# A change to a kernel

A Trainium2 kernel in Tile for eight cores. Each change is traced through the code before it is run; then its result is given, and at the end why.

## The inputs

From the reference program:

~~~python
D_MODEL = 2048
BATCH = 1
SEQ = 256
DEPTH = 1
GRID_W = 64
CTX_LEN = 256
N_HEADS_ATTN = 16
HEAD_DIM = 64
D_ATTN = N_HEADS_ATTN * HEAD_DIM
D_MIX = D_MODEL
D_CONV = D_MIX - D_ATTN
N_CONV_GROUPS = 16
CONV_WIDTH = 3
WIN_H = 8
WIN_W = 16
ROW_BLOCK = 2
D_FF = 5632
ROPE_BASE = 10000.0
EPS = 1e-6
N_MOD = 9
SPLITS = (D_ATTN, 2 * D_ATTN, 3 * D_ATTN, 3 * D_ATTN + D_CONV, 3 * D_ATTN + 2 * D_CONV)
D_IN = 3 * D_ATTN + 3 * D_CONV
kernel_name = "hybrid_na_shortconv_macaron_dit_layer"
_drawn_inputs = setup_float32
def setup_float32(seed: int = 0) -> dict:
    key = jax.random.key(0)
    ks = jax.random.split(key, 24)
    f32 = jnp.float32
    L, D = DEPTH, D_MODEL
    def nrm(k, shape, s):
        return jax.random.normal(k, shape, f32) * s
    def gain(k, shape):
        return 1.0 + 0.05 * jax.random.normal(k, shape, f32)
    return {
        "x": nrm(ks[0], (BATCH, SEQ, D), 1.0),
        "c": nrm(ks[1], (BATCH, D), 1.0),
        "ctx": nrm(ks[2], (BATCH, CTX_LEN, D), 1.0),
        "c_ctx": nrm(ks[3], (D,), 1.0),
        "w_ada": nrm(ks[4], (L, D, N_MOD * D), 0.5 * D ** -0.5),
        "b_ada": nrm(ks[5], (L, N_MOD * D), 0.02),
        "ff1_norm": gain(ks[6], (L, D)),
        "ff1_w_in": nrm(ks[7], (L, D, 2 * D_FF), D ** -0.5),
        "ff1_w_out": nrm(ks[8], (L, D_FF, D), D_FF ** -0.5),
        "mix_norm": gain(ks[9], (L, D)),
        "w_in": nrm(ks[10], (L, D, D_IN), D ** -0.5),
        "q_norm": gain(ks[11], (L, HEAD_DIM)),
        "k_norm": gain(ks[12], (L, HEAD_DIM)),
        "rpb": nrm(ks[13], (L, N_HEADS_ATTN, 2 * WIN_H - 1, 2 * WIN_W - 1), 0.1),
        "conv_w": nrm(ks[14], (L, CONV_WIDTH, D_CONV), CONV_WIDTH ** -0.5),
        "conv_b": nrm(ks[15], (L, D_CONV), 0.02),
        "out_norm_attn": gain(ks[16], (L, D_ATTN)),
        "out_norm_conv": gain(ks[17], (L, D_CONV)),
        "w_out": nrm(ks[18], (L, D_MIX, D), D_MIX ** -0.5),
        "ff2_norm": gain(ks[19], (L, D)),
        "ff2_w_in": nrm(ks[20], (L, D, 2 * D_FF), D ** -0.5),
        "ff2_w_out": nrm(ks[21], (L, D_FF, D), D_FF ** -0.5),
    }
def setup_float32(seed=0):
    import zlib
    import numpy as np
    out = dict(_drawn_inputs(seed))
    spreads = {}
    factors = {'ff1_norm': 7.116,
     'mix_norm': 2.911,
     'q_norm': 8.0,
     'k_norm': 8.0,
     'rpb': 40.716,
     'conv_b': 64.0,
     'out_norm_attn': 25.79,
     'out_norm_conv': 25.75,
     'ff2_norm': 8.0}
    for name, (base, spread) in spreads.items():
        noise = np.random.default_rng([zlib.crc32(name.encode()), seed]).standard_normal(out[name].shape)
        drawn = base * np.exp(spread * noise) if base else spread * noise
        out[name] = __import__('jax').numpy.asarray(drawn.astype(out[name].dtype))
    for name, factor in factors.items():
        out[name] = (out[name] * factor).astype(out[name].dtype)
    return out
def setup_inputs():
    return {k: jnp.asarray(v).astype(jnp.bfloat16) for k, v in setup_float32(0).items()}
~~~

## The kernel

This version passes the check below. Parts that the changes do not touch are left out, as marked.

~~~python
import numpy as np
import ml_dtypes
import concourse.bass as bass
import concourse.tile as tile
from concourse import mybir
BF = mybir.dt.bfloat16
F32 = mybir.dt.float32
F16 = mybir.dt.float16
HS = 2.0 ** -6
ALU = mybir.AluOpType
ACT = mybir.ActivationFunctionType
AX = mybir.AxisListType
GROUPS = [list(range(8))]
D = 2048
EPS = 1e-6
# ... lines 16 to 28 left out
def _tables():
# ... lines 30 to 33 left out
    cs = np.concatenate([np.cos(ar), np.cos(ar), np.cos(ac), np.cos(ac)], 1)
# ... lines 35 to 38 left out
    kc = np.arange(64)
# ... lines 40 to 49 left out
def kernel(tc, ins, outs):
# ... lines 51 to 64 left out
    ):
        def T(shape, dt=F32, name=None, tag=None, pool=ap, **kw):
            return pool.tile(shape, dt, name=name, tag=tag or name, **kw)
        nbank = [0]
        rot = list(range(8))
        def PS(shape, dt=F32):
            b = rot[nbank[0] % len(rot)]
            nbank[0] += 1
            return pp.tile(shape, dt, name=f"bank{b}", tag=f"bank{b}")
# ... lines 74 to 106 left out
        for cc in range(2):
            nc.sync.dma_start(out=par[12 + 9 * cc:21 + 9 * cc, :], in_=bav[:, bass.ds(pid * 2 + cc, 1), :].rearrange("j c q -> j (c q)"))
        load_ada(0)
        for nm, r0, n in rows:
            nc.gpsimd.dma_start(out=par[r0:r0 + n, :], in_=ins[nm][0].rearrange("(r q) -> r q", q=128))
        nc.gpsimd.dma_start(out=par[8:11, :], in_=ins["conv_w"][0])
        eyf = T([128, 128], F32, "eyf", pool=cp)
        nc.gpsimd.dma_start(out=eyf[:], in_=eyef[:, :])
        w1v = ins["ff1_w_in"][0].rearrange("(k p) (s c) -> p k s c", p=128, s=2)
        w2v = ins["ff2_w_in"][0].rearrange("(k p) (s c) -> p k s c", p=128, s=2)
        def load_ffin(v, nm, ks, ts, after=None):
            for k in ks:
                t = wp.tile([128, 2, 704], BF, name=f"{nm}{k}", tag=f"ffin{k}")
                bulk(t[:], v[:, k, :, bass.ds(pid * 704, 704)], after=after)
                after = None
                ts.append(t)
# ... lines 123 to 138 left out
        def rsqrt(dst, src, scale, bias, shape, nm):
            m = shape[1]
            x = T(shape, F32, f"rqx{nm}")
            y = T(shape, F32, f"rqy{nm}")
            t = T(shape, F32, f"rqt{nm}")
            nc.vector.tensor_scalar(x[:], src, 256.0 * scale, 256.0 * bias, ALU.mult, ALU.add)
            nc.vector.tensor_scalar(t[:].bitcast(I32), x[:].bitcast(I32), 1, None, ALU.logical_shift_right)
            nc.vector.tensor_scalar(y[:].bitcast(I32), t[:].bitcast(I32), -1, 0x5F3759DF, ALU.mult, ALU.add)
            for off in (-3.0, -12.0):
                o = dst if off == -12.0 else y[:]
                if m <= 2:
                    for c in range(m):
                        nc.vector.scalar_tensor_tensor(t[:, c:c + 1], y[:, c:c + 1], y[:, c:c + 1], x[:, c:c + 1], ALU.mult, ALU.mult)
                else:
                    nc.vector.tensor_tensor(t[:], y[:], y[:], ALU.mult)
                    nc.vector.tensor_tensor(t[:], t[:], x[:], ALU.mult)
                nc.vector.scalar_tensor_tensor(o, t[:], off, y[:], ALU.add, ALU.mult)
# ... lines 156 to 162 left out
        def norm_b(xT, i, t):
            t16 = t[:].bitcast(F16)
            for g in range(2):
# ... lines 166 to 169 left out
                (nc.vector.tensor_copy if g else nc.scalar.copy)(xT[:, g * 8:(g + 1) * 8, i * 128:(i + 1) * 128], ps[:])
        xnT = T([128, 16, 256], F16, "xnT")
        cnT = T([128, 16, 256], F16, "cnT")
# ... lines 173 to 175 left out
        pps = PS([128, 32], BF)
        nc.tensor.transpose(pps[:, :30], par[:30, :], ident[:30, :30])
        pt = T([128, 32], F32, "pt", pool=cp)
        nc.vector.tensor_copy(pt[:, :30], pps[:, :30])
        pb1 = T([128, 18], F32, "pb1", pool=cp)
        nc.vector.tensor_scalar(pb1[:], pt[:, 12:30], 1.0, None, ALU.add)
        def ada_mm(j):
            ps = PS([128, 2, 2], F32)
# ... lines 184 to 187 left out
        def bias2(j, b=None):
            src = (pt[:, 12:30] if b is None else b[:]).rearrange("p (c j) -> p j c", c=2)[:, j]
            return src.unsqueeze(2).to_broadcast([128, 2, 2])
        def ada_scale(j, grow, dst, mul=1.0):
            ps = ada_mm(j)
            t = T([128, 2, 2], F32, f"adat{j}")
            nc.vector.tensor_tensor(t[:], ps[:], bias2(j, pb1), ALU.add)
            g = pt[:, grow:grow + 2].unsqueeze(2).to_broadcast([128, 2, 2])
            if mul != 1.0:
                nc.vector.scalar_tensor_tensor(dst, t[:], float(mul), g, ALU.mult, ALU.mult)
            else:
                nc.vector.tensor_tensor(dst, t[:], g, ALU.mult)
        def ada_shift(j, dst):
            ps = ada_mm(j)
            nc.vector.tensor_tensor(dst, ps[:], bias2(j), ALU.add)
        def ada_gate(j, dst, mul):
            ps = ada_mm(j)
            nc.vector.tensor_tensor(dst, ps[:], bias2(j), ALU.add)
            if mul != 1.0:
                nc.vector.tensor_scalar(dst, dst, mul, None, ALU.mult)
        def ag(out, in_, pat, stream=None, extra=()):
            pairs = [(out, in_, pat)] + list(extra)
            with tc.collective(replica_groups=GROUPS, shared_outs=[o for o, _, _ in pairs], sems=1, stream=stream) as cc:
                (recv,) = cc.sems
                n = 0
                for o, i, p in pairs:
                    n += cc.remote_dma_broadcast_einops(o, i, remote_sem=recv, repeat=p, sizes={"a": 4, "p": 16} if "(a p)" in p else None)
                cc.wait_inc(recv, n, acquire=[o for o, _, _ in pairs])
        def ag2(out, in_, out2, in2, mid=None):
            with tc.collective(replica_groups=GROUPS, shared_outs=[out, out2], sems=2) as cc:
                r0, r1 = cc.sems
                n0 = cc.remote_dma_broadcast_einops(out, in_, remote_sem=r0, repeat="R p f -> S p R f")
                if mid:
                    mid()
                n1 = cc.remote_dma_broadcast_einops(out2, in2, remote_sem=r1, repeat="R p f -> S p R f")
                cc.wait_inc(r0, n0, acquire=[out])
                cc.wait_inc(r1, n1, acquire=[out2])
        def a2a(out, in_, stream=None):
            with tc.collective(replica_groups=GROUPS, shared_outs=[out], sems=1, stream=stream) as cc:
                (recv,) = cc.sems
                n = cc.remote_dma_broadcast_einops(out, in_, remote_sem=recv, rearrange="R p S f -> S p R f")
                cc.wait_inc(recv, n, acquire=[out])
# ... lines 230 to 237 left out
        qkg = T([128, 2], BF, "qkg", pool=cp)
        for j, nm in enumerate(("q_norm", "k_norm")):
            for hh in range(2):
                nc.gpsimd.dma_start(out=qkg[hh * 64:(hh + 1) * 64, j:j + 1], in_=ins[nm][0].rearrange("(p o) -> p o", o=1))
        bias = T([128, 2, 2, 256], BF, "bias", pool=cp)
        rp = ins["rpb"]
        for qt in range(2):
            for h in range(2):
                for a in range(2):
                    off = h * 465 + (7 - (2 * qt + 1 - a)) * 31 + 15 - 63
                    src = bass.AP(rp[:].tensor, off, [[1, 64], [31, 4], [1, 64]])
                    nc.gpsimd.dma_start(out=bias[a * 64:(a + 1) * 64, qt, h, :].rearrange("p (r c) -> p r c", r=4), in_=src)
        def modulate_k(dst, src, mods, k, v):
            g, b = mods[:, k // 2, k % 2, v:v + 1], mods[:, k // 2, k % 2, 2 + v:3 + v]
            if k % 2:
                return nc.scalar.activation(dst, src, ACT.Identity, bias=b, scale=g)
            return nc.vector.tensor_scalar(dst, src, g, b, ALU.mult, ALU.add)
# ... lines 255 to 258 left out
        hidx = T([128, 6, 256], F16, "hidx")
        hidc = T([128, 6, 256], F16, "hidc")
        nc.vector.memset(hidx[64:128, 5, :], 0.0)
        nc.vector.memset(hidc[64:128, 5, :], 0.0)
        def silu_to(src, n, nm, p=128):
            t = T([128, n], F32, nm, tag={"s5x": "s50", "s5c": "s51"}.get(nm, nm))
            nc.scalar.activation(t[:p], src, ACT.Silu)
            return t
        def swiglu(dst, s, lo, hi):
            nc.vector.scalar_tensor_tensor(dst[0:64], lo, HS, s[0:64], ALU.mult, ALU.mult)
            if hi is not None:
                nc.vector.scalar_tensor_tensor(dst[64:128], hi, HS, s[64:128], ALU.mult, ALU.mult)
        nbank[0] = 0
        banks = [PS([128, 512], F32) for _ in range(6)]
# ... lines 273 to 277 left out
        load_ffin(w1v, "w1_", range(4, 5), w1, after=m1_here)
        ct = [T([128, 2048], BF, f"ct{i}", tag=f"rcv{i}") for i in range(2)]
        bulk(ct[0][:], ins["ctx"][0, 0:128, :])
        load_ffin(w1v, "w1_", range(5, 8), w1)
        bulk(ct[1][:], ins["ctx"][0, 128:256, :])
        load_ffin(w1v, "w1_", range(8, 16), w1)
        xs = T([128, 2, 256], BF, "xs")
        csd = T([128, 2, 256], BF, "csd")
        nc.sync.dma_start(out=xs[:], in_=ins["x"][0].rearrange("(t p) c -> p t c", p=128)[:, :, bass.ds(pid * 256, 256)])
        nc.sync.dma_start(out=csd[:], in_=ins["ctx"][0].rearrange("(t p) c -> p t c", p=128)[:, :, bass.ds(pid * 256, 256)])
# ... lines 288 to 290 left out
        w1o = [wp.tile([128, 2, 2048], BF, name=f"w1o{i}", tag=f"wq{i}") for i in range(2)] + w1o
# ... lines 292 to 294 left out
        wo = wp.tile([128, 16, 256], BF, name="wo", tag="wo")
# ... lines 296 to 299 left out
        wmix = [wp.tile([128, 16, 2, 128], BF, name=f"wmix{i}", tag=f"wm{i}") for i in range(3)]
# ... lines 301 to 305 left out
        for k in range(16):
# ... lines 307 to 313 left out
            for i in range(5):
                nc.tensor.matmul(banks[i][:, 0:256], lhsT=lhs_in(w1, k, i), rhs=hx[:, k, :], start=(k == 0), stop=(k == 15), skip_group_check=True)
                nc.tensor.matmul(banks[i][:, 256:512], lhsT=lhs_in(w1, k, 5 + i), rhs=hx[:, k, :], start=False, stop=(k == 15), skip_group_check=True)
            nc.tensor.matmul(banks[5][:, 0:256], lhsT=lhs_in(w1, k, 10), rhs=hx[:, k, :], start=(k == 0), stop=(k == 15), skip_group_check=True)
# ... lines 318 to 327 left out
        class FFIn:
            def __init__(self, w, h, n, nm):
                self.w, self.h, self.n, self.nm = w, h, n, nm
                ps = PS([128, n], F32)
# ... lines 332 to 335 left out
            def pair(self, i, dst, dst5):
                n = self.n
                ps = PS([128, 2, n], F32)
# ... lines 339 to 342 left out
                swiglu(dst, s, self.prev, ps[0:64, 1, :])
# ... lines 344 to 347 left out
        for i in range(5):
            ffc.pair(i, hidc[:, i, :], hidc[:, 5, :])
        class FF2In:
            def __init__(self, w, h, n, nm):
                self.w, self.h, self.n, self.nm = w, h, n, nm
                ps = PS([128, n + 1], F32)
# ... lines 354 to 356 left out
            def begin(self, rb):
                n, self.rb, ps = self.n, rb, self.ps0
                bi = T([128, 1], F32, f"ffb5{self.nm}")
                nc.scalar.copy(bi[:], ps[:, n:n + 1])
                t = T([128, n], F32, f"fft5{self.nm}", tag="cgs")
                nc.vector.tensor_tensor(t[:], ps[:, 0:n], rb, ALU.mult)
                self.prev = (t[64:128], bi[64:128])
                self.s5 = T([128, n], F32, f"s5{self.nm}", tag=f"s5{self.nm[-1]}")
                nc.scalar.activation(self.s5[0:64], t[0:64], ACT.Silu, bias=bi[0:64], scale=1.0)
            def pair(self, i):
                n = self.n
                ps = PS([128, 2, n + 1], F32)
# ... lines 369 to 372 left out
            def finish(self, i, ps, dst, dst5):
                n = self.n
                bi = T([128, 2], F32, f"ffb{i % 3}")
                nc.scalar.copy(bi[:], ps[:, :, n])
                t = T([128, 2, n], F32, f"fft{i % 3}", tag=("ta0", "tb0", "tc0")[i % 3])
                nc.vector.tensor_tensor(t[:], ps[:, :, 0:n], self.rb.unsqueeze(1).to_broadcast([128, 2, n]), ALU.mult)
                s = T([128, n], F32, f"sil{i % 3}h", tag=f"sil{i % 2}")
                nc.scalar.activation(s[:], t[:, 0, :], ACT.Silu, bias=bi[:, 0:1], scale=1.0)
                nc.vector.scalar_tensor_tensor(dst[0:64], self.prev[0], self.prev[1], s[0:64], ALU.add, ALU.mult)
                nc.vector.scalar_tensor_tensor(dst[64:128], t[0:64, 1, :], bi[0:64, 1:2], s[64:128], ALU.add, ALU.mult)
                self.prev = (t[64:128, 1, :], bi[64:128, 1:2])
                if i == 4:
                    nc.vector.scalar_tensor_tensor(dst5[0:64], self.prev[0], self.prev[1], self.s5[0:64], ALU.add, ALU.mult)
        def shard_T(src, nm):
            o = T([128, 2, 256], F32, nm)
            ps = PS([128, 2, 256], BF)
            for h in range(2):
                for t in range(2):
                    nc.tensor.transpose(ps[:, h, t * 128:(t + 1) * 128], src[:, t, h * 128:(h + 1) * 128], ident)
            nc.vector.tensor_copy(o[:], ps[:])
            return o
        xTs = shard_T(xs, "xTs")
        cTs = shard_T(csd, "cTs")
        def ff1_out_part(hid, half, snd, Ss):
            for S in Ss:
                d = S * 2 + half
                ps = PS([128, 256], F32)
                for k in range(6):
                    nc.tensor.matmul(ps[:], lhsT=w1o[k // 2][:, k % 2, d * 128:(d + 1) * 128], rhs=hid[:, k, :], start=(k == 0), stop=(k == 5))
                (nc.vector.tensor_copy if S % 2 else nc.scalar.copy)(snd[:, S, :], ps[:])
        def resid(dst, rcv, base, gate):
            nc.vector.tensor_tensor(rcv[:, 0:4, :], rcv[:, 0:4, :], rcv[:, 4:8, :], ALU.add)
            nc.vector.tensor_tensor(rcv[:, 0:2, :], rcv[:, 0:2, :], rcv[:, 2:4, :], ALU.add)
            nc.vector.tensor_tensor(rcv[:, 0, :], rcv[:, 0, :], rcv[:, 1, :], ALU.add)
            nc.vector.scalar_tensor_tensor(dst, rcv[:, 0, :], gate, base, ALU.mult, ALU.add)
        def stats_col(dst, srcs, n):
            m = n // 128
            ps = PS([128, m], F32)
            for t in range(m):
                for i, q in enumerate(srcs):
                    nc.tensor.matmul(ps[:, t:t + 1], lhsT=q[:, t * 128:(t + 1) * 128], rhs=ones[:, 0:1], start=(i == 0), stop=(i == len(srcs) - 1))
            nc.vector.tensor_copy(dst, ps[:])
        def rstd_cols(r8, m, nm):
            r = T([128, m], F32, f"rc{nm}")
            nc.vector.tensor_reduce(r[:], r8.rearrange("p r m -> p m r"), AX.X, ALU.add)
            rsqrt(r[:], r[:], HS * HS / D, HS * HS * EPS, [128, m], f"c{nm}")
            return r
        def bcast_cols(dst, r, m, nm):
            ps = PS([128, m, 128], F32)
            for j in range(m):
                dg = T([128, 128], F32, f"dg{j}")
                nc.vector.tensor_scalar(dg[:], eyf[:], r[:, j:j + 1], None, ALU.mult)
                nc.tensor.matmul(ps[:, j, :], lhsT=onesf[:], rhs=dg[:], start=True, stop=True)
            nc.scalar.copy(dst, ps[:])
        FT = {"x": "xnT", "c": "cnT", "f0": "tok0", "f1": "tok1"}
        class Share:
# ... lines 429 to 435 stand in the diff
            def shift(self, sh):
                nc.vector.tensor_copy(self.xb[:, :, self.n:self.n + 2], sh.unsqueeze(2).to_broadcast([128, 2, 2]))
            def half(self, h, x1, gm):
                nc.vector.tensor_scalar(self.xb[:, h, 0:self.n], x1, gm, None, ALU.mult)
                nc.scalar.activation(self.sq[:, h, :], x1, ACT.Square)
            def bufs(self):
                self.r8 = T([128, 8, self.m], F32, f"r8{self.nm}")
                self.col = T([128, self.m], F32, f"col{self.nm}")
            def stats(self):
                stats_col(self.col[:], [self.sq[:, 0, :], self.sq[:, 1, :]], self.n)
            def ap(self, h=None):
                if h is None:
                    return self.full[:].rearrange("p r h f -> p r (h f)"), self.xb[:].rearrange("p h f -> p (h f)")
                return self.full[:, :, h, :], self.xb[:, h, :]
            def rstd(self):
                return rstd_cols(self.r8[:], self.m, self.nm)
        gate1 = T([128, 2, 2], F32, "gate1")
        g2 = T([128, 2, 2], F32, "g2")
        s2 = T([128, 2, 2], F32, "s2")
        ada_gate(2, gate1[:], 0.5 / HS)
        ada_scale(4, 2, g2[:], HS)
        ada_shift(3, s2[:])
        for qt in range(2):
            nc.vector.tensor_tensor(bias[:, qt], bias[:, qt], mask.unsqueeze(1).to_broadcast([128, 2, 256]), ALU.add)
        GA = "R p f -> S p R f"
        A2 = "R p S f -> S p R f"
        x1 = xTs
        x1c = cTs
        shx = Share(256, "x")
        shx.shift(s2[:, :, 0])
        shc = Share(256, "c")
        shc.shift(s2[:, :, 1])
        rx = [T([128, 8, 256], F16, f"rcvx{h}", tag=f"rcv{h}") for h in range(2)]
        rc = [T([128, 8, 256], F16, f"rcvc{h}", tag=f"tok{h}") for h in range(2)]
        cx = tc.collective(replica_groups=GROUPS, sems=9,
                           shared_outs=[t[:] for t in rx + rc] + [shx.full[:], shx.r8[:], shc.full[:], shc.r8[:]])
        cc = cx.__enter__()
        sm = cc.sems
        LO, HI = range(4), range(4, 8)
        def send(hid, half, rcv, sem, mid=None):
            snd = T([128, 8, 256], F16, f"snd{half}")
            ff1_out_part(hid, half, snd, LO)
            if mid:
                mid()
            ff1_out_part(hid, half, snd, HI)
            return cc.remote_dma_broadcast_einops(rcv[half][:], snd[:], remote_sem=sem, rearrange=A2)
        n = send(hidx, 0, rx, sm[0])
        cc.wait_inc(sm[0], n, acquire=[rx[0][:]])
        n = send(hidx, 1, rx, sm[1])
        resid(x1[:, 0, :], rx[0], xTs[:, 0, :], gate1[:, 0, 0:1])
        shx.half(0, x1[:, 0, :], g2[:, 0, 0:1])
        cc.wait_inc(sm[1], n, acquire=[rx[1][:]])
        def x_res():
            resid(x1[:, 1, :], rx[1], xTs[:, 1, :], gate1[:, 1, 0:1])
            shx.half(1, x1[:, 1, :], g2[:, 1, 0:1])
            o, i = shx.ap()
# ... lines 492 to 521 stand in the diff
            ps = PS([128, 257], F32) if ps is None else ps
            for k in ks:
                nc.tensor.matmul(ps[:], lhsT=wmix[s // 2][:, k, s % 2, :], rhs=h[:, k, 0:257], start=(k == 0), stop=(k == 15))
            return ps
        def scaled(ps, rb, nm, tag):
            b = T([128, 1], F32, f"b{nm}")
            nc.scalar.copy(b[:], ps[:, 256:257])
            t = T([128, 256], F32, f"t{nm}", tag=tag)
            nc.vector.tensor_tensor(t[:], ps[:, 0:256], rb, ALU.mult)
            return t, b
        def head_a(ps, rb, j, nm, tag, dt):
            t, b = scaled(ps, rb, nm, tag)
            sq = T([128, 256], BF, f"hsq{nm}")
            nc.scalar.activation(sq[:], t[:], ACT.Square, bias=b[:], scale=1.0)
            g = T([128, 256], dt, f"hg{nm}")
            nc.vector.tensor_scalar(g[:], t[:], b[:], qg[:, j:j + 1], ALU.add, ALU.mult)
            return g, sq
        def head_ss(sq):
            ps = PS([128, 256], F32)
            nc.tensor.matmul(ps[:], lhsT=blk, rhs=sq[:], start=True, stop=True)
# ... lines 542 to 548 stand in the diff
            nc.tensor.matmul(ps[:], lhsT=perm16[:], rhs=g[:], start=True, stop=True)
            return ps
        def head_rot(g, pr, r, dst, ta, tb):
            t1 = T([128, 256], F32, "rot1", tag=ta)
# ... lines 553 to 559 stand in the diff
            t, b = scaled(ps, rb, nm, tag)
            vb = T([128, 256], BF, f"vb{nm}")
            nc.scalar.activation(vb[:], t[:], ACT.Identity, bias=b[:], scale=1.0)
            def fin():
                pv = PS([128, 2, 128], BF)
                for tt in range(2):
                    nc.tensor.transpose(pv[:, tt, :], vb[:, tt * 128:(tt + 1) * 128], ident)
                nc.scalar.copy(vv[:, t0:t0 + 2, :], pv[:])
            return fin
        qp = proj(0, hmx)
        bcast_cols(rbx[:].rearrange("p (a b) -> p a b", a=2), rcx, 2, "rx")
        kp = proj(1, hmx)
        gq, sqq = head_a(qp, rbx[:], 0, "q", "ta0", F16)
        resid(x1c[:, 1, :], rc[1], cTs[:, 1, :], gate1[:, 1, 1:2])
# ... lines 574 to 599 stand in the diff
        load_ada(8)
# ... lines 601 to 612 stand in the diff
        rbc = T([128, 256], F32, "rbc")
# ... lines 614 to 626 stand in the diff
        gate3 = T([128, 2, 2], F32, "gate3")
        g2s = T([128, 2, 2], F32, "g2s")
        UNITS = [(qt, h) for qt in range(2) for h in range(2)]
# ... lines 630 to 649 stand in the diff
            nc.vector.reciprocal(sums[:, i:i + 1], sums[:, i:i + 1])
            dgs[u] = T([128, 128], F16, f"sdg{i}")
            nc.vector.tensor_scalar(dgs[u][:], ident16[:], sums[:, i:i + 1], None, ALU.mult)
        def soft_c(u):
            qt, h = u
# ... lines 655 to 661 stand in the diff
            po = [PS([128, 128], F32) for _ in range(2)]
            for h in range(2):
                for kt in range(4):
# ... lines 665 to 673 stand in the diff
        c8 = T([128, 8, 2], F32, "c8")
        ccol = T([128, 2], F32, "ccol")
        cvs = T([128, 256], BF, "cvs")
# ... lines 677 to 719 stand in the diff
        nc.vector.tensor_scalar(g2s[:], gate2[:], SQC, None, ALU.mult)
        shf = [Share(128, f"f{t}") for t in range(2)]
# ... lines 722 to 730 stand in the diff
                for r in range(8):
# ... lines 732 to 750 stand in the diff
        ns = []
        for t in range(2):
# ... lines 753 to 800 stand in the diff
            lo2.append(lf)
            pst = PS([128, 256], F32)
# ... lines 803 to 808 stand in the diff
            seq += [(hid2[t][1][:, r, a, :], w2o[(3 + a) // 2][:, (3 + a) % 2, r, :]) for a in range(2) for r in range(8)]
            seq += [(lo2[t][:, a, :], w2l[:, a, :]) for a in range(4)]
            for i, (l, r) in enumerate(seq):
                nc.tensor.matmul(ps[:], lhsT=l, rhs=r, start=(i == 0), stop=(i == len(seq) - 1))
            ot = T([128, 256], F32, f"ot{t}", tag=f"ta{t}")
            nc.vector.tensor_tensor(ot[:], ps[:], gtok[:], ALU.mult)
            ob = T([128, 256], BF, f"ob{t}")
            nc.vector.tensor_tensor(ob[:], ot[:], x2tok[:, t, :], ALU.add)
            of = T([128, 8, 256], BF, f"of{t}", tag=f"rcv{t}")
            ag(of[:], ob[:], "R p f -> S p R f")
            nc.sync.dma_start(out=outs[0][0, t * 128:(t + 1) * 128, :], in_=of[:].rearrange("p r f -> p (r f)"))
~~~

## The check

Each version is built for the chip and then run in the instruction-level simulator with its race detector on. The run must end, and the outputs must be finite and agree with the reference within bounds. A version can fail by a data race, a semaphore race, a deadlock, NaN or inf, wrong values, a read of memory that it has not written, or a refusal by the build. The simulator fills memory that was never written with NaN and refuses most reads of bytes that still belong to an earlier tile. Tile gives a tile its slot at its first write; tiles of one tag take their slots in the order in which the code first writes them, while other ready work may be reordered; a deadlock over slots is found when the kernel is built. The race detector takes semaphore waits and drains, with what follows from them, as order. Queue order serves between TensorE's matmuls and transposes, except in the row-tile case below; on another engine it does not order a compute instruction's write after an earlier compute instruction's read, whatever the distance. It also counts as data races, when nothing orders them, two engines on one PSUM bank and 32-partition quadrant, reads included; two matmuls from different row tiles of one tiling mode into one bank and quadrant; and two Pool instructions in which different Q7 cores both read or both write the same 16 partitions, the cores being counted from each operand's start partition. A wait on an engine's compute instruction covers its earlier compute instructions. Most reads of SBUF or PSUM bytes last written under another tensor's name are refused, padding included.

## Change 1, to the kernel above

~~~diff
--- before.py
+++ after.py
@@ -429,7 +429,7 @@
             def __init__(self, n, nm):
                 self.n, self.nm, self.m = n, nm, n // 128
                 self.xb = T([128, 2, n + 2], F16, f"xb{nm}")
-                self.sq = T([128, 2, n], BF, f"sq{nm}", tag="sq")
+                self.sq = T([128, 2, n], BF, f"sq{nm}", tag="hsqq" if nm == "f1" else "sq")
                 self.full = T([128, 8, 2, n + 2], F16, f"full{nm}", tag=FT[nm])
                 self.h = self.full[:].rearrange("p r h f -> p (r h) f")
                 self.bufs()
@@ -492,30 +492,43 @@
             return cc.remote_dma_broadcast_einops(o, i, remote_sem=sm[2], repeat=GA)
         nx = []
         nc0 = send(hidc, 0, rc, sm[4], lambda: nx.append(x_res()))
-        def x_stats():
-            shx.stats()
-            nx.append(cc.remote_dma_broadcast_einops(shx.r8[:], shx.col[:], remote_sem=sm[3], repeat=GA))
-            cc.wait_inc(sm[2], nx[0], acquire=[shx.full[:]])
-            cc.wait_inc(sm[3], nx[1], acquire=[shx.r8[:]])
-            cc.wait_inc(sm[4], nc0, acquire=[rc[0][:]])
-        nc1 = send(hidc, 1, rc, sm[5], x_stats)
         w2 = []
-        load_ffin(w2v, "w2_", range(6), w2)
         hmx = shx.h
+        snd = T([128, 8, 256], F16, "snd1")
+        ff1_out_part(hidc, 1, snd, range(3))
+        shx.stats()
+        nx.append(cc.remote_dma_broadcast_einops(shx.r8[:], shx.col[:], remote_sem=sm[3], repeat=GA))
+        cc.wait_inc(sm[2], nx[0], acquire=[shx.full[:]])
+        cc.wait_inc(sm[4], nc0, acquire=[rc[0][:]])
         resid(x1c[:, 0, :], rc[0], cTs[:, 0, :], gate1[:, 0, 1:2])
         shc.half(0, x1c[:, 0, :], g2[:, 0, 1:2])
         o, i = shc.ap(0)
         nh0 = cc.remote_dma_broadcast_einops(o, i, remote_sem=sm[6], repeat=GA)
+        ff1_out_part(hidc, 1, snd, range(3, 8))
+        nc1 = cc.remote_dma_broadcast_einops(rc[1][:], snd[:], remote_sem=sm[5], rearrange=A2)
+        cc.wait_inc(sm[3], nx[1], acquire=[shx.r8[:]])
         cc.wait_inc(sm[5], nc1, acquire=[rc[1][:]])
-        rcx = shx.rstd()
+        load_ffin(w2v, "w2_", range(6), w2)
+        qg = T([128, 2], F32, "qg")
+        nc.vector.tensor_copy(qg[:, 0:1], qkg[:, 0:1])
+        nc.vector.tensor_scalar(qg[:, 1:2], qkg[:, 1:2], 8.0, None, ALU.mult)
+        zp = T([128, 258], F32, "zp", tag="zp")
+        nc.vector.memset(zp[:], 0.0)
+        eps = {}
+        for nm, v in (("d", HS * HS * EPS), ("h", 64 * EPS), ("o", 1024 * EPS)):
+            eps[nm] = T([128, 1], F32, f"eps{nm}")
+            nc.vector.memset(eps[nm][:], v)
+        def ars(dst, src, scale, nm):
+            nc.scalar.activation(dst, src, ACT.Abs_reciprocal_sqrt, bias=eps[nm][:], scale=scale)
+        def core_sum(r8, m, nm):
+            r = T([128, m], F32, f"cs{nm}")
+            nc.vector.tensor_reduce(r[:], r8.rearrange("p r m -> p m r"), AX.X, ALU.add)
+            return r
+        rcx = core_sum(shx.r8[:], 2, "x")
+        ars(rcx[:], rcx[:], HS * HS / D, "d")
         qT = T([128, 256], F16, "qT")
         kT = T([128, 512], F16, "kT")
         vv = T([128, 4, 128], BF, "vv")
-        qg = T([128, 2], F32, "qg")
-        nc.vector.tensor_copy(qg[:, 0:1], qkg[:, 0:1])
-        nc.vector.tensor_scalar(qg[:, 1:2], qkg[:, 1:2], 8.0, None, ALU.mult)
-        scd = T([128, 1], F32, "scd")
-        nc.vector.memset(scd[:], 64 * EPS)
         rbx = T([128, 256], F32, "rbx")
         def proj(s, h, ks=range(16), ps=None):
             ks = list(ks)
@@ -542,7 +555,7 @@
             return ps
         def head_sqrt(ps, nm, tag):
             r = T([128, 256], F32, f"hr{nm}", tag=tag)
-            nc.scalar.activation(r[:], ps[:], ACT.Sqrt, bias=scd[:], scale=1.0)
+            ars(r[:], ps[:], 1.0, "h")
             return r
         def head_rot_mm(g):
             ps = PS([128, 256], F32)
@@ -553,7 +566,6 @@
             t2 = T([128, 256], F32, "rot2", tag=tb)
             nc.vector.tensor_tensor(t1[:], g[:], rope[:, 0, :], ALU.mult)
             nc.vector.tensor_tensor(t2[:], pr[:], rope[:, 1, :], ALU.mult)
-            nc.vector.reciprocal(r[:], r[:])
             nc.vector.tensor_tensor(t1[:], t1[:], t2[:], ALU.add)
             nc.vector.tensor_tensor(dst, t1[:], r[:], ALU.mult)
         def v_T(ps, rb, nm, tag, t0):
@@ -574,26 +586,26 @@
         shc.half(1, x1c[:, 1, :], g2[:, 1, 1:2])
         o, i = shc.ap(1)
         nh1 = cc.remote_dma_broadcast_einops(o, i, remote_sem=sm[7], repeat=GA)
-        vp = proj(2, hmx)
         prq = head_rot_mm(gq)
         rq = head_sqrt(head_ss(sqq), "q", "tc0")
+        vp = proj(2, hmx)
         gk, sqk = head_a(kp, rbx[:], 1, "k", "ta1", F16)
-        head_rot(gq, prq, rq, qT[:], "tb0", "cgs")
         shc.stats()
         n2 = cc.remote_dma_broadcast_einops(shc.r8[:], shc.col[:], remote_sem=sm[8], repeat=GA)
         cc.wait_inc(sm[6], nh0, acquire=[shc.full[:]])
         cc.wait_inc(sm[7], nh1, acquire=[shc.full[:]])
         cc.wait_inc(sm[8], n2, acquire=[shc.r8[:]])
         cx.__exit__(None, None, None)
+        head_rot(gq, prq, rq, qT[:], "tb0", "cgs")
         conv1 = proj(4, hmx)
         prk = head_rot_mm(gk)
         rk = head_sqrt(head_ss(sqk), "k", "tc1")
         vx_fin = v_T(vp, rbx[:], "vx", "ta0", 0)
         head_rot(gk, prk, rk, kT[:, 0:256], "tb1", "cgs")
         conv2 = proj(5, hmx)
-        conv0 = proj(3, hmx)
         hmc = shc.h
-        rcc = shc.rstd()
+        rcc = core_sum(shc.r8[:], 2, "c")
+        ars(rcc[:], rcc[:], HS * HS / D, "d")
         load_ada(7)
         load_ada(6)
         load_ffin(w2v, "w2_", range(6, 16), w2)
@@ -601,12 +613,6 @@
         w2o = [wp.tile([128, 2, 8, 256], BF, name=f"w2o{i}", tag=f"wq{i}") for i in range(3)]
         w2l = wp.tile([128, 4, 256], BF, name="w2l", tag="w2l")
         w2ov = ins["ff2_w_out"][0].rearrange("(r f) c -> f r c", r=8)
-        c1t, c1b = scaled(conv1, rbx[:], "c1", "tb0")
-        c2t, c2b = scaled(conv2, rbx[:], "c2", "tc0")
-        zp = T([128, 258], F32, "zp", tag="xs")
-        nc.vector.memset(zp[:], 0.0)
-        nc.scalar.activation(c1t[:], c1t[:], ACT.Identity, bias=c1b[:], scale=1.0)
-        nc.vector.scalar_tensor_tensor(zp[:, 1:257], c2t[:], c2b[:], c1t[:], ALU.add, ALU.mult)
         kcp = proj(1, hmc, range(0, 16, 2))
         proj(1, hmc, range(1, 16, 2), kcp)
         vx_fin()
@@ -614,13 +620,13 @@
         bcast_cols(rbc[:].rearrange("p (a b) -> p a b", a=2), rcc, 2, "rc")
         vcp = proj(2, hmc)
         gc, sqc_ = head_a(kcp, rbc[:], 1, "kc", "ta1", F32)
-        ssc = head_ss(sqc_)
-        rkc = head_sqrt(ssc, "kc", "tc1")
-        c0t, c0b = scaled(conv0, rbx[:], "c0", "csd")
-        nc.vector.reciprocal(rkc[:], rkc[:])
+        rkc = head_sqrt(head_ss(sqc_), "kc", "tc1")
+        c1t, c1b = scaled(conv1, rbx[:], "c1", "tb0")
+        nc.scalar.activation(c1t[:], c1t[:], ACT.Identity, bias=c1b[:], scale=1.0)
+        c2t, c2b = scaled(conv2, rbx[:], "c2", "tc0")
         nc.vector.tensor_tensor(kT[:, 256:512], gc[:], rkc[:], ALU.mult)
         vc_fin = v_T(vcp, rbc[:], "vc", "ta0", 2)
-        vc_fin()
+        nc.vector.scalar_tensor_tensor(zp[:, 1:257], c2t[:], c2b[:], c1t[:], ALU.add, ALU.mult)
         g3 = T([128, 2, 2], F32, "g3")
         s3 = T([128, 2, 2], F32, "s3")
         gate2 = T([128, 2, 2], F32, "gate2")
@@ -630,20 +636,30 @@
         scb = {u: PS([128, 512], F32) for u in UNITS}
         for u in UNITS:
             nc.tensor.matmul(scb[u][:, 0:256], lhsT=anti, rhs=bias[:, u[0], u[1], :], start=True, stop=False, skip_group_check=True)
-        for u in UNITS:
+        def qk(u, lo):
             qt, h = u
             hp = slice(h * 64, (h + 1) * 64)
-            nc.tensor.matmul(scb[u][:, 0:256], lhsT=qT[hp, qt * 128:(qt + 1) * 128], rhs=kT[hp, 0:256], start=False, stop=True, skip_group_check=True)
-            nc.tensor.matmul(scb[u][:, 256:512], lhsT=qT[hp, qt * 128:(qt + 1) * 128], rhs=kT[hp, 256:512], start=False, stop=True, skip_group_check=True)
+            ks = slice(lo * 256, (lo + 1) * 256)
+            nc.tensor.matmul(scb[u][:, ks], lhsT=qT[hp, qt * 128:(qt + 1) * 128], rhs=kT[hp, ks], start=False, stop=True, skip_group_check=True)
+        mx = T([128, 2, 4], F32, "mx")
+        nm = T([128, 4], F32, "nm")
+        for u in UNITS:
+            qk(u, 0)
+        for i, u in enumerate(UNITS):
+            qk(u, 1)
+        conv0 = proj(3, hmx)
+        vc_fin()
+        for i, u in enumerate(UNITS):
+            nc.vector.tensor_reduce(mx[:, 0, i:i + 1], scb[u][:, 0:256], AX.X, ALU.max, negate=True)
         prt = [T([128, 2, 512], F16, f"pr{qt}", tag=("hidx", "hidc")[qt]) for qt in range(2)]
         sums = T([128, 4], F32, "sums")
         dgs = {}
         def soft_a(u):
             qt, h = u
             i = qt * 2 + h
-            nm = T([128, 1], F32, f"nm{i}")
-            nc.vector.tensor_reduce(nm[:], scb[u][:], AX.X, ALU.max, negate=True)
-            nc.scalar.activation(prt[qt][:, h, :], scb[u][:], ACT.Exp, bias=nm[:], accum_out=sums[:, i:i + 1])
+            nc.vector.tensor_reduce(mx[:, 1, i:i + 1], scb[u][:, 256:512], AX.X, ALU.max, negate=True)
+            nc.vector.tensor_tensor(nm[:, i:i + 1], mx[:, 0, i:i + 1], mx[:, 1, i:i + 1], ALU.min)
+            nc.scalar.activation(prt[qt][:, h, :], scb[u][:], ACT.Exp, bias=nm[:, i:i + 1], accum_out=sums[:, i:i + 1])
         def soft_b(u):
             qt, h = u
             i = qt * 2 + h
@@ -655,7 +671,7 @@
             ps = PS([128, 4, 128], F32)
             for kt in range(4):
                 nc.tensor.matmul(ps[:, kt, :], lhsT=prt[qt][:, h, kt * 128:(kt + 1) * 128], rhs=dgs[u][:], start=True, stop=True)
-            pT = T([128, 4, 128], F16, f"pT{qt}{h}", tag=f"t{'ab'[qt]}{h}")
+            pT = T([128, 4, 128], F16, f"pT{qt}{h}", tag={(0, 0): "tb1", (1, 0): "rbc"}.get(u))
             (nc.vector.tensor_copy if h else nc.scalar.copy)(pT[:], ps[:])
             return pT
         def pv(qt, pts):
@@ -665,9 +681,10 @@
                     nc.tensor.matmul(po[h][:], lhsT=vv[:, kt, :], rhs=pts[h][:, kt, :], start=(kt == 0), stop=(kt == 3))
             asn = T([128, 128], BF, f"asn{qt}")
             asq = T([128, 128], BF, f"asq{qt}")
+            nc.scalar.activation(asn[0:64], po[0][0:64], ACT.Identity, scale=pt[0:64, 6:7])
+            nc.vector.tensor_scalar(asn[64:128], po[1][64:128], pt[64:128, 6:7], None, ALU.mult)
             for h in range(2):
                 hp = slice(h * 64, (h + 1) * 64)
-                nc.vector.tensor_scalar(asn[hp], po[h][hp], pt[hp, 6:7], None, ALU.mult)
                 nc.scalar.activation(asq[hp], po[h][hp], ACT.Square)
             return asn, asq
         cvf = T([128, 8, 256], BF, "cvf", tag="snd0")
@@ -677,43 +694,47 @@
         af = [T([128, 8, 128], BF, f"af{qt}", tag=f"rcv{qt}") for qt in range(2)]
         a8 = [T([128, 8, 1], F32, f"a8{qt}") for qt in range(2)]
         acol = [T([128, 1], F32, f"acol{qt}") for qt in range(2)]
-        cx = tc.collective(replica_groups=GROUPS, shared_outs=[cvf[:], c8[:]] + [t[:] for t in af + a8], sems=4)
+        cx = tc.collective(replica_groups=GROUPS, shared_outs=[cvf[:], c8[:]] + [t[:] for t in af + a8], sems=6)
         cc = cx.__enter__()
         sm = cc.sems
+        yc = T([128, 256], F32, "yc")
         soft_a((0, 0))
         soft_a((0, 1))
         soft_b((0, 0))
+        soft_a((1, 0))
+        soft_b((0, 1))
+        soft_a((1, 1))
         ada_gate(5, gate2[:], 1.0)
-        soft_b((0, 1))
-        soft_a((1, 0))
-        soft_a((1, 1))
+        c0t, c0b = scaled(conv0, rbx[:], "c0", "csd")
         p00, p01 = soft_c((0, 0)), soft_c((0, 1))
         soft_b((1, 0))
         soft_b((1, 1))
+        nc.vector.tensor_scalar(yc[:], zp[:, 0:256], pt[:, 8:9], pt[:, 11:12], ALU.mult, ALU.add)
+        nc.vector.scalar_tensor_tensor(yc[:], zp[:, 1:257], pt[:, 9:10], yc[:], ALU.mult, ALU.add)
         asn, asq = pv(0, (p00, p01))
         n0 = cc.remote_dma_broadcast_einops(af[0][:], asn[:], remote_sem=sm[0], repeat=GA)
+        p10, p11 = soft_c((1, 0)), soft_c((1, 1))
         stats_col(acol[0][:], [asq[:]], 128)
-        n0 += cc.remote_dma_broadcast_einops(a8[0][:], acol[0][:], remote_sem=sm[0], repeat=GA)
-        p10, p11 = soft_c((1, 0)), soft_c((1, 1))
+        n0b = cc.remote_dma_broadcast_einops(a8[0][:], acol[0][:], remote_sem=sm[3], repeat=GA)
+        nc.vector.scalar_tensor_tensor(yc[:], zp[:, 2:258], pt[:, 10:11], yc[:], ALU.mult, ALU.add)
+        nc.vector.scalar_tensor_tensor(yc[:], c0t[:], c0b[:], yc[:], ALU.add, ALU.mult)
         asn, asq = pv(1, (p10, p11))
         n1 = cc.remote_dma_broadcast_einops(af[1][:], asn[:], remote_sem=sm[1], repeat=GA)
-        stats_col(acol[1][:], [asq[:]], 128)
-        n1 += cc.remote_dma_broadcast_einops(a8[1][:], acol[1][:], remote_sem=sm[1], repeat=GA)
-        yc = T([128, 256], F32, "yc")
-        nc.vector.tensor_scalar(yc[:], zp[:, 0:256], pt[:, 8:9], pt[:, 11:12], ALU.mult, ALU.add)
-        nc.vector.scalar_tensor_tensor(yc[:], zp[:, 1:257], pt[:, 9:10], yc[:], ALU.mult, ALU.add)
-        nc.vector.scalar_tensor_tensor(yc[:], zp[:, 2:258], pt[:, 10:11], yc[:], ALU.mult, ALU.add)
-        nc.vector.scalar_tensor_tensor(yc[:], c0t[:], c0b[:], yc[:], ALU.add, ALU.mult)
         nc.vector.tensor_scalar(cvs[:], yc[:], pt[:, 7:8], None, ALU.mult)
         csq = T([128, 256], BF, "csq")
         nc.scalar.activation(csq[:], yc[:], ACT.Square)
         n2 = cc.remote_dma_broadcast_einops(cvf[:], cvs[:], remote_sem=sm[2], repeat=GA)
         ada_scale(7, 4, g3[:], HS)
+        stats_col(acol[1][:], [asq[:]], 128)
+        n1b = cc.remote_dma_broadcast_einops(a8[1][:], acol[1][:], remote_sem=sm[4], repeat=GA)
         stats_col(ccol[:], [csq[:]], 256)
-        n2 += cc.remote_dma_broadcast_einops(c8[:], ccol[:], remote_sem=sm[2], repeat=GA)
-        cc.wait_inc(sm[0], n0, acquire=[af[0][:], a8[0][:]])
-        cc.wait_inc(sm[1], n1, acquire=[af[1][:], a8[1][:]])
-        cc.wait_inc(sm[2], n2, acquire=[cvf[:], c8[:]])
+        n2b = cc.remote_dma_broadcast_einops(c8[:], ccol[:], remote_sem=sm[5], repeat=GA)
+        cc.wait_inc(sm[0], n0, acquire=[af[0][:]])
+        cc.wait_inc(sm[3], n0b, acquire=[a8[0][:]])
+        cc.wait_inc(sm[1], n1, acquire=[af[1][:]])
+        cc.wait_inc(sm[2], n2, acquire=[cvf[:]])
+        cc.wait_inc(sm[4], n1b, acquire=[a8[1][:]])
+        cc.wait_inc(sm[5], n2b, acquire=[c8[:]])
         cx.__exit__(None, None, None)
         ada_shift(6, s3[:])
         SQC = float(np.sqrt(1024.0))
@@ -722,9 +743,8 @@
         for t in range(2):
             shf[t].shift(s3[:, :, 0])
         def norm_rows(dst, r8, m, nm):
-            r = T([128, m], F32, f"nr{nm}")
-            nc.vector.tensor_reduce(r[:], r8.rearrange("p r m -> p m r"), AX.X, ALU.add)
-            rsqrt(r[:], r[:], 1.0, 1024 * EPS, [128, m], f"w{nm}")
+            r = core_sum(r8, m, nm)
+            ars(r[:], r[:], 1.0, "o")
             bcast_cols(dst, r, m, nm)
         def w_out_mm(ps, s, src, tok):
             for h in range(2):
@@ -732,19 +752,20 @@
                     nc.tensor.matmul(ps[:, h, :], lhsT=wo[:, s * 8 + r, h * 128:(h + 1) * 128], rhs=src[:, r, tok], start=(r == 0), stop=(r == 7))
         rra = [T([128, 1, 128], F32, f"rra{t}", tag=f"ta{t}") for t in range(2)]
         pa = [PS([128, 2, 128], F32) for t in range(2)]
+        pc = PS([128, 2, 256], F32)
+        rrc = T([128, 2, 128], F32, "rrc", tag="cgs")
+        xc = T([128, 2, 256], F32, "xc", tag="cTs")
+        x2s = []
         w_out_mm(pa[0], 0, af[0], slice(0, 128))
         norm_rows(rra[0][:], a8[0][:], 1, "a0")
+        w_out_mm(pc, 1, cvf, slice(0, 256))
+        norm_rows(rrc[:], c8[:], 2, "cv")
+        for h in range(2):
+            nc.vector.scalar_tensor_tensor(xc[:, h, :], pc[:, h, :], g2s[:, h, 0:1], rrc[:].rearrange("p a b -> p (a b)"), ALU.mult, ALU.mult)
+        for h in range(2):
+            nc.vector.tensor_tensor(x1[:, h, :], x1[:, h, :], xc[:, h, :], ALU.add)
         w_out_mm(pa[1], 0, af[1], slice(0, 128))
         norm_rows(rra[1][:], a8[1][:], 1, "a1")
-        pc = PS([128, 2, 256], F32)
-        w_out_mm(pc, 1, cvf, slice(0, 256))
-        rrc = T([128, 2, 128], F32, "rrc", tag="cgs")
-        norm_rows(rrc[:], c8[:], 2, "cv")
-        xc = T([128, 2, 256], F32, "xc", tag="cTs")
-        x2s = []
-        for h in range(2):
-            nc.vector.scalar_tensor_tensor(xc[:, h, :], pc[:, h, :], g2s[:, h, 0:1], rrc[:].rearrange("p a b -> p (a b)"), ALU.mult, ALU.mult)
-            nc.vector.tensor_tensor(x1[:, h, :], x1[:, h, :], xc[:, h, :], ALU.add)
         cx = tc.collective(replica_groups=GROUPS, shared_outs=[t[:] for f in shf for t in (f.full, f.r8)], sems=4)
         cc = cx.__enter__()
         sm = cc.sems
@@ -753,48 +774,60 @@
             tok = slice(t * 128, (t + 1) * 128)
             for h in range(2):
                 nc.vector.scalar_tensor_tensor(xc[:, h, tok], pa[t][:, h, :], g2s[:, h, 0:1], rra[t][:, 0, :], ALU.mult, ALU.mult)
+            for h in range(2):
                 nc.vector.tensor_tensor(x1[:, h, tok], x1[:, h, tok], xc[:, h, tok], ALU.add)
+            for h in range(2):
                 shf[t].half(h, x1[:, h, tok], g3[:, h, 0:1])
             x2s.append(x1[:, :, tok])
             o, i = shf[t].ap()
             ns.append(cc.remote_dma_broadcast_einops(o, i, remote_sem=sm[2 * t], repeat=GA))
+        ada_gate(8, gate3[:], 0.5)
+        for t in range(2):
             shf[t].stats()
             ns.append(cc.remote_dma_broadcast_einops(shf[t].r8[:], shf[t].col[:], remote_sem=sm[2 * t + 1], repeat=GA))
         for t in range(2):
-            cc.wait_inc(sm[2 * t], ns[2 * t], acquire=[shf[t].full[:]])
-            cc.wait_inc(sm[2 * t + 1], ns[2 * t + 1], acquire=[shf[t].r8[:]])
+            cc.wait_inc(sm[2 * t], ns[t], acquire=[shf[t].full[:]])
+        for t in range(2):
+            cc.wait_inc(sm[2 * t + 1], ns[2 + t], acquire=[shf[t].r8[:]])
         cx.__exit__(None, None, None)
-        ada_gate(8, gate3[:], 0.5)
+        warm = T([128, 1], F32, "warm")
+        nc.scalar.activation(warm[:], g3[:, 0, 0:1], ACT.Silu)
         for k in range(5):
             bulk(w2o[k // 2][:, k % 2], w2ov[k * 128:(k + 1) * 128, :, bass.ds(pid * 256, 256)])
         for r in range(8):
             bulk(w2l[r * 16:(r + 1) * 16], ins["ff2_w_out"][0, r * 704 + 640:(r + 1) * 704, :].rearrange("(a p) c -> p a c", p=16)[:, :, bass.ds(pid * 256, 256)])
         hid2, lo2 = [], []
         x2tok = T([128, 2, 256], F32, "x2tok", tag="cTs")
+        GTOK = []
+        def gate_rows():
+            gbc = T([128, 2, 128], F32, "gbc", tag="rbx")
+            for h in range(2):
+                nc.vector.tensor_copy(gbc[:, h, :], gate3[:, h, 0:1].to_broadcast([128, 128]))
+            gps = PS([128, 256], F32)
+            for h in range(2):
+                nc.tensor.matmul(gps[:, h * 128:(h + 1) * 128], lhsT=gbc[:, h, :], rhs=eyf[:], start=True, stop=True)
+            gtok = T([128, 256], F32, "gtok", tag="yc")
+            nc.scalar.copy(gtok[:], gps[:])
+            GTOK.append(gtok)
+        rb2 = [T([128, 128], F32, f"rb2{t}") for t in range(2)]
         for t in range(2):
             hs = T([128, 5, 128], BF, f"hs{t}", tag=("hidx", "hidc")[t])
             ls = T([64, 128], BF, f"ls{t}")
             hf_ = [T([128, 8, 3, 128], BF, f"hfa{t}", tag=("xnT", "cnT")[t]), T([128, 8, 2, 128], BF, f"hfb{t}", tag=f"snd{t}")]
             lf = T([128, 4, 128], BF, f"lf{t}", tag=("sq", "csd")[t])
             ff2 = FF2In(w2, shf[t].h, 128, f"f{t}")
-            rb2 = T([128, 128], F32, f"rb2{t}")
             for i in range(5):
                 ps = ff2.pair(i)
                 if i == 0:
-                    bcast_cols(rb2[:].unsqueeze(1), shf[t].rstd(), 1, f"f{t}")
-                    ff2.begin(rb2[:])
+                    if t == 0:
+                        for tt in range(2):
+                            bcast_cols(rb2[tt][:].unsqueeze(1), shf[tt].rstd(), 1, f"f{tt}")
+                    ff2.begin(rb2[t][:])
                 ff2.finish(i, ps, hs[:, i, :], ls)
-                if i == 1 and t == 0:
-                    gbc = T([128, 2, 128], F32, "gbc", tag="rbx")
-                    for h in range(2):
-                        nc.vector.tensor_copy(gbc[:, h, :], gate3[:, h, 0:1].to_broadcast([128, 128]))
-                    gps = PS([128, 256], F32)
-                    for h in range(2):
-                        nc.tensor.matmul(gps[:, h * 128:(h + 1) * 128], lhsT=gbc[:, h, :], rhs=eyf[:], start=True, stop=True)
-                    gtok = T([128, 256], F32, "gtok", tag="yc")
-                    nc.scalar.copy(gtok[:], gps[:])
                 if i == 2:
                     ag(hf_[0][:].rearrange("p r a f -> p r (a f)"), hs[:, 0:3, :].rearrange("p a f -> p (a f)"), "R p f -> S p R f")
+                if i == 3 and t == 0:
+                    gate_rows()
             ag(hf_[1][:].rearrange("p r a f -> p r (a f)"), hs[:, 3:5, :].rearrange("p a f -> p (a f)"), "R p f -> S p R f",
                extra=[(lf[:], ls[:], "R (a p) f -> S (R p) a f")])
             hid2.append(hf_)
@@ -803,6 +836,7 @@
             for h in range(2):
                 nc.tensor.transpose(pst[:, h * 128:(h + 1) * 128], x2s[t][:, h, :], eyf[:])
             nc.scalar.copy(x2tok[:, t, :], pst[:])
+        gtok = GTOK[0]
         for t in range(2):
             ps = PS([128, 256], F32)
             seq = [(hid2[t][0][:, r, a, :], w2o[a // 2][:, a % 2, r, :]) for a in range(3) for r in range(8)]
~~~

### Trace

1. The hunks, in order.
 - `Share.sq` of "f1" takes tag `hsqq`.
 - The ctx send is split: `snd1` carries S 0..2, then 3..7. The waits on sm[2..5] move.
 - `zp` gets its own tag, and `eps`, `ars` and `core_sum` are added.
 - `head_sqrt` uses `Abs_reciprocal_sqrt`, and the reciprocals are removed.
 - `head_rot` for q, `conv0`, the `scaled` calls and `vc_fin` move.
 - Scores become `qk(u, lo)` with the tiles `mx` and `nm`. The `pT` tags change.
 - `asn` is split over two engines. The mix collective has 6 semaphores.
 - `norm_rows` uses `ars`, and the output projection is reordered.
 - The f0/f1 stats come after both halves, with `ns` re-indexed.
 - `warm`, `gate_rows` and a shared `rb2` list are added.

2. Does any wait in the first collective precede its send, on every core? The order is: x_res broadcast to sm[2], `nc0` to sm[4], stats to sm[3], wait sm[2], wait sm[4], `nh0` to sm[6], `nc1` to sm[5], wait sm[3], wait sm[5]. Every awaited send is issued above its wait and needs no later wait. Each semaphore carries one broadcast, so no count can be met by another's increments. `rc[0]` is read by `resid` after its acquire, and `shx.r8` by `core_sum` after sm[3]. `range(3)` plus `range(3, 8)` fills all eight rows of `snd` before it is sent. The order holds.

3. Tag `sq` here: `sqx` is written by `shx.half` and read by `shx.stats()`. `sqc` is first written by `shc.half(0)`, after that stats call, so its slot frees. Later `sqf0` and `sqf1` are both live before either `stats()`. On one slot `sqf1` would need stats 0 first. The tag `hsqq` separates them: `hsqq` is [128,256] BF, 512 bytes, and `sqf1` is 2*128*2 = 512 bytes. The last read of `hsqq` is `head_ss(sqq)`, long before.

4. Arithmetic of `ars`. The old `rsqrt` multiplies scale and bias by 256. Its passes leave y1 = -2y, then t = 4, and 4 - 12 = -8, giving 16y, so the result is 1/sqrt(scale*src + bias). The new biases are HS*HS*EPS with scale HS*HS/D, and 1024*EPS with scale 1. Both agree with the old calls. The head path had Sqrt with 64*EPS then reciprocal, and the new form has 64*EPS and scale 1. No second reciprocal remains: the one in `head_rot` and the one on `rkc` are both deleted. The `eps` tiles are memset before use. The Trainium skill warns of accuracy for `Rsqrt` and `Reciprocal` on ScalarE and does not say so of this function. The error allowance is therefore a small open risk.

5. PSUM slots, taking rotation over eight banks from `qp` as b0: bcast b1, kp b2, prq b3, ssq b4, vp b5, stats b6, conv1 b7, prk b0, ssk b1, conv2 b2, kcp b3, `vx_fin` b4, bcast b5, vcp b6, `head_ss(sqc_)` b7. The last wants conv1's bank while `scaled(conv1,...)` stands one line later. Is that a cycle? The copy of conv1 needs only conv1, `rbx` and slot `tb0`, and `tb0`'s earlier tile ends with q's `head_rot`. None of these needs `head_ss`. The work is ready and may be placed first, so the release arrives and there is no cycle. The live setting of `rot` is in left-out lines; with another rotation the same independence holds.

6. Next banks: scb b0..b3, conv0 b4, `vc_fin` b5, gate5 b6, `soft_c` b7 and b0, `po` b1 and b2, `soft_c` b3 and b4, stats b5. The scb tiles are all read by the four `soft_a` calls that stand above `soft_c`. conv0 is emptied by `scaled(conv0,...)` above its reuse. No cycle here.

7. Scores: the bias matmul with start=True covers columns 0:256 and clears the bank's bits. qk(u,0) adds onto those columns, and qk(u,1) writes 256:512, where bits are clear, so it overwrites. This matches the Trainium skill's PSUM page. Row tiles: u's h fixes rows 0-63 or 64-127, and each u has its own bank, so two row tiles of one tiling mode do not meet in one bank. `mx` holds negated maxima, and `ALU.min` of -a and -b is -max(a,b), which is the bias wanted. For i = 0, 2 and 3 the columns match u = (0,0), (1,0), (1,1). The kernel-level `nm` is bound after the eps loop, and helpers taking `nm` shadow it, so `soft_a` sees the tile.

8. `vv`: `vc_fin` writes columns 2:4 before `pv` reads kt 2 and 3. `asn[0:64]` comes from `po[0]` on ScalarE with a [64,1] scale operand, and `asn[64:128]` from `po[1]` on VectorE. They touch separate banks. The following Square on `po[1][64:128]` meets the VectorE read in one bank, and Tile serialises such a pair.

9. `pT` tags: (0,0) takes `tb1`, whose last tile is k's rot1; (1,0) takes `rbc`, last read in the vc `scaled`. Each is 4*128*2 = 1024 bytes against 256*4 = 1024. The other two get `tag or name`, thus their own slots. `zp` columns 0 and 257 keep the memset's zeros, columns 1:257 are written before `yc`, and nothing shares its tag. Growth is about 1032 + 2048 bytes plus small columns, less the dropped rsqrt scratch. The SBUF total cannot be formed from the printed lines.

10. Mix collective: sm[0] to sm[5] carry n0, n1, n2, n0b, n1b and n2b, one send each, and each wait names the matching pair. In the f0/f1 collective `ns` is [full0, full1, r8_0, r8_1]. The waits use ns[t] on sm[2t] and ns[2+t] on sm[2t+1], which fit.

11. Output side: `xc` is used for the conv term over 256 columns and then overwritten per token half after the adds read it. The sums are the same. `rrc` follows rot2 on `cgs`, and `x2tok` follows `xc` on `cTs`. gate8 stays after shift6, so the ada order 5, 7, 6, 8 is unchanged. `gate_rows` runs at t=0, i=3, its `gtok` slot `yc` being last read by the cvs and Square lines, and `GTOK[0]` exists before use. Both `rb2` are written at t=0, i=0, after the r8 waits. `warm` is written only, from a ready `g3`.

12. No fault is established. The riskiest new access is `head_ss(sqc_)` taking a bank that conv1 may still hold, closed by the independent `scaled(conv1, rbx[:], "c1", "tb0")`. What remains is the unseen space total and the unseen accuracy of the new activation. The forecast is a pass.

Verdict before the run: it passes the check (chance of passing: 77 in 100).

### Result

The version deadlocked.

~~~text
concourse.bass_interp.DeadlockException: Deadlock detected!
Tile w2o0_1584 (needed by I-2119, InstDMACopy from kernel.py::76) is waiting for a slot of tag 'wq0' of pool 'wts' (bufs=1); all of that tag's slots are held by ada7_1555.
Tile bank0_1643 (needed by I-1644, InstMatmult from kernel.py::554) is waiting for a slot of tag 'bank0' (without tag= or offset=, a tile's tag is its name) of pool 'ps' (bufs=1); all of that tag's slots are held by bank0_1500.
If the tiles on a line above must be live at the same time, raise bufs= for their tag or give some of them another tag.
Core 0, ins I-1646, InstActivation from kernel.py::522 deadlocked waiting for instruction I-1644, InstMatmult from kernel.py::554 to complete in instruction I-1646
Core 0, ins I-1648, InstTensorCopy from kernel.py::541 deadlocked waiting for instruction I-1646, InstActivation from kernel.py::522 to start in instruction I-1648
Core 0, ins I-1650, InstTensorTensor from kernel.py::543 deadlocked waiting for instruction I-1648, InstTensorCopy from kernel.py::541 to complete in instruction I-1650
Core 0, ins I-1651, InstActivation from kernel.py::625 deadlocked waiting for instruction I-1650, InstTensorTensor from kernel.py::543 to complete in instruction I-1651
Core 0, ins I-1651, InstActivation from kernel.py::625 deadlocked waiting for instruction I-1648, InstTensorCopy from kernel.py::541 to complete in instruction I-1651
Core 0, ins I-1653, InstTensorCopy from kernel.py::541 deadlocked waiting for instruction I-1651, InstActivation from kernel.py::625 to start in instruction I-1653
Core 0, ins I-1655, InstTensorTensor from kernel.py::543 deadlocked waiting for instruction I-1653, InstTensorCopy from kernel.py::541 to complete in instruction I-1655
Core 0, ins I-1655, InstTensorTensor from kernel.py::543 deadlocked waiting for instruction I-1650, InstTensorTensor from kernel.py::543 to start in instruction I-1655
[cut]
~~~

## Trying a fix

bank0_1643, written by the head_ss matmul I-1644 at line 554, waits for bank0_1500. Counting eight tiles back (prk, ssk, conv2, kcp, vx_fin, bcast, vcp, then this one) makes the holder conv1, likely with an eight-bank rotation. The change put `scaled(conv1, ...)` below `head_ss(sqc_)`. Its ACT copy I-1648 waits for activation I-1646 (`ars`, line 522) to start, and I-1646 needs I-1644; conv1 is therefore never read out. Step 5 took that copy as free to go first, which the message denies. The wq0 line, ada7_1555 against w2o0_1584, is downstream: ada7 is read later. The message is cut. The repair must empty conv1 before `head_ss(sqc_)` claims its bank. Swapping two lines does so; conv2 and conv0 are already emptied above the reuse of their banks.

~~~diff
--- before.py
+++ after.py
@@ -621,6 +621,6 @@
         vcp = proj(2, hmc)
         gc, sqc_ = head_a(kcp, rbc[:], 1, "kc", "ta1", F32)
+        c1t, c1b = scaled(conv1, rbx[:], "c1", "tb0")
         rkc = head_sqrt(head_ss(sqc_), "kc", "tc1")
-        c1t, c1b = scaled(conv1, rbx[:], "c1", "tb0")
         nc.scalar.activation(c1t[:], c1t[:], ACT.Identity, bias=c1b[:], scale=1.0)
         c2t, c2b = scaled(conv2, rbx[:], "c2", "tc0")
~~~

Both reads of conv1 now precede the matmul that takes its bank, and they need only conv1, `rbx` and `tb0`, free since q's `head_rot`. In code order every later bank is read out before reuse: conv2 before scb, conv0 before the fourth `soft_c`, pa[0] before the second f stats. No tile is added. The hidden risks are a race or the accuracy of `Abs_reciprocal_sqrt`, neither reached by the failing build; they weigh less than the closed cycle. Chance of passing: 82 in 100.

The patched version passed the check.

The pass confirms that emptying conv1 before the sum for `sqc_` ends the cycle, and that the wq0 line needed no repair of its own. The setting of `rot` is in left-out lines, so the holder was found by counting with eight banks; the pass bears that count out, since the patch moves only the reads of conv1. It does not prove the other hunks one by one, and the patched version was not run on a chip. The patch cures the fault for the check, giving up only the later place of conv1's copy and product. Just above `head_a(kcp, ...)` would also do by the code.

## Why change 1 failed

The rule comes from the message: in the order being built, a ScalarE instruction waits for the earlier-coded ScalarE instruction to start. In such an order a read that empties a bank must therefore not stand below work of its own engine that waits, directly or through other instructions, for the next tile on that bank. Before the change, both `scaled` calls, for conv1 and conv2, stood above `kcp`, so each bank was empty well before the rotation came round to it.

On a chip. The build stops while the instructions are being ordered, so no program exists and nothing reaches a chip.

The trace in hindsight. Step 5 is the false one. It found the pair and then closed it with "The work is ready and may be placed first". It checked data and slot `tb0` but not the engine: the copy in `scaled` and the activation in `ars` are both ScalarE work. That a reordering would happen was assumed.

The diff gave the warning, since it moved the readers of conv1 and conv2 down past several bank allocations. Step 12 named the same pair as the riskiest access, repeated the closure and forecast a pass.

The distance of eight allocations in step 5 was right; its bank names are relative to `qp` and are not those of the message. The patched version passed, so the space total and the accuracy that step 12 left open did not fail the check.

To carry over. When a change moves the reads that empty a PSUM tile, count the bank allocations up to the next one on that bank, and check that no read stands in the code below an instruction of its own engine that waits, directly or through others, for that next tile. Reads that stand above the next tile's first write are clear of this cycle. Do not count on the scheduler to lift a read over such an instruction.
